# A change to a kernel

A Trainium2 kernel in raw Bass. Each change is traced through the code before it is run; then its result is given, and at the end why.

## The inputs

From the reference program:

~~~python
D_MODEL = 1024
BATCH = 1
SEQ = 2048
DEPTH = 1
D_MIX = D_MODEL
HG_HEADS = 4
HG_DK = 128
HG_DV = 128
HG_WIDTH = HG_HEADS * HG_DV
HG_CHUNK = 64
AT_HEADS = 8
AT_HEAD_DIM = 64
AT_WIDTH = AT_HEADS * AT_HEAD_DIM
DILATED_PATTERNS = ((128, 1), (512, 4), (2048, 16))
ATT_BLOCK = 128
ROPE_THETA = 10000.0
NORM_EPS = 1e-6
IN_SPLITS = (HG_HEADS * HG_DK, HG_HEADS * HG_DK, HG_WIDTH, HG_WIDTH,
             AT_WIDTH, AT_WIDTH, AT_WIDTH, AT_WIDTH)
IN_COLS = sum(IN_SPLITS)
kernel_name = "hgrn2_dilated_attn_parallel_hybrid"
_drawn_inputs = setup_inputs
def setup_inputs(seed: int = 0) -> dict:
    key = jax.random.key(seed)
    ks = jax.random.split(key, 8)
    x = jax.random.normal(ks[0], (BATCH, SEQ, D_MODEL), jnp.float32)
    norm_w = 1.0 + 0.02 * jax.random.normal(ks[1], (DEPTH, D_MODEL), jnp.float32)
    w_in = jax.random.normal(ks[2], (DEPTH, D_MODEL, IN_COLS), jnp.float32) * D_MODEL ** -0.5
    hgrn_lb_logits = 0.5 * jax.random.normal(ks[3], (DEPTH + 1, HG_HEADS * HG_DK), jnp.float32)
    hg_norm_w = 1.0 + 0.02 * jax.random.normal(ks[4], (DEPTH, HG_HEADS * HG_DV), jnp.float32)
    w_out = jax.random.normal(ks[5], (DEPTH, D_MIX, D_MODEL), jnp.float32) * D_MIX ** -0.5
    final_norm_w = 1.0 + 0.02 * jax.random.normal(ks[6], (D_MODEL,), jnp.float32)
    return {"x": x, "norm_w": norm_w, "w_in": w_in, "hgrn_lb_logits": hgrn_lb_logits,
            "hg_norm_w": hg_norm_w, "w_out": w_out, "final_norm_w": final_norm_w}
def setup_inputs(seed=0):
    import zlib
    import numpy as np
    out = dict(_drawn_inputs(seed))
    spreads = {}
    factors = {'norm_w': 4.613, 'hgrn_lb_logits': 2.71, 'hg_norm_w': 7.514, 'final_norm_w': 2.738}
    for name, (base, spread) in spreads.items():
        noise = np.random.default_rng([zlib.crc32(name.encode()), seed]).standard_normal(out[name].shape)
        drawn = base * np.exp(spread * noise) if base else spread * noise
        out[name] = __import__('jax').numpy.asarray(drawn.astype(out[name].dtype))
    for name, factor in factors.items():
        out[name] = (out[name] * factor).astype(out[name].dtype)
    return out
~~~

## The kernel

This version passes the check below. Parts that the changes do not touch are left out, as marked.

~~~python
import itertools
from contextlib import ExitStack
import numpy as np
import concourse.bass as bass
from concourse import mybir
F32 = mybir.dt.float32
F32R = mybir.dt.float32r
I32 = mybir.dt.int32
ALU = mybir.AluOpType
ACT = mybir.ActivationFunctionType
P = 128
SEQ, D = 2048, 1024
# ... lines 13 to 16 left out
AT_BLOCKS = AT_UNITS * 4
AT_TILES = AT_UNITS * 16
HG_PIECES = 4 * (2 * HG_UNITS + 3)
# ... lines 20 to 26 left out
PLAIN = 4
KEPT = 2
PAIRS = (TILES - PLAIN) // 2
BLOCKS_OF_PAIR = 7
PRODUCTS = 7
MX_SLOTS = 4
BLOCKS = 4
# ... lines 34 to 52 left out
        tiles = [("T", u, tile + i) for i in range(HG_TILES[u][b])]
# ... lines 54 to 79 left out
def filler_parts():
# ... lines 81 to 85 left out
    return [(kind, n, part) for kind, n in groups for part in range(PARTS)]
# ... lines 87 to 95 left out
def far_runs(tile):
    runs, kk, many = [], 0, tile // CH % BLOCKS + 1
    while kk < many:
        run = min(many - kk, FAR_SLOTS - far_slot(tile, kk) % FAR_SLOTS)
# ... lines 100 to 104 left out
def build(nc, x, w_groups, w_units, w_out, norm_w, gate_g, lb_logits, final_w, rope, near_mask, far_mask, tri_masks, out):
# ... lines 106 to 111 left out
    with ExitStack() as ctx:
# ... lines 113 to 115 left out
        def sem(name):
            return ctx.enter_context(nc.semaphore(name))
# ... lines 118 to 131 left out
        class Room:
            def __init__(self):
                self.at = 0
            def take(self, *shape):
# ... lines 136 to 141 left out
                elif len(shape) == 3:
# ... lines 143 to 222 left out
        T_RAW = (W_AT + 4096, W_AT, W_AT + 6144, W_AT + 2048)
        t_raw = [at(f"t_raw{i}", a, [4, 512]) for i, a in enumerate(T_RAW)]
# ... lines 225 to 243 left out
        def level_cols(l, i):
            first = (0, 256, 0, 256, 384)[l] + 64 * i
            return slice(first, first + 64)
# ... lines 247 to 256 left out
        x_landed0, x_landed1, xsq_done = sem("x_landed0"), sem("x_landed1"), sem("xsq_done")
        rstd_done, xn_done, xT_done = sem("rstd_done"), sem("xn_done"), sem("xT_done")
        un_done, uhi_done, ulo_done = sem("un_done"), sem("uhi_done"), sem("ulo_done")
        w_landed0, w_landed1, hi_done = sem("w_landed0"), sem("w_landed1"), sem("hi_done")
        lo_done, vz_ready, sig_done = sem("lo_done"), sem("vz_ready"), sem("sig_done")
        gate_done, gated, vg_stored0 = sem("gate_done"), sem("gated"), sem("vg_stored0")
        vg_stored1, q_ready, f_ready = sem("vg_stored1"), sem("q_ready"), sem("f_ready")
        sq_done, f_read, q_read = sem("sq_done"), sem("f_read"), sem("q_read")
        fk_ready, lev_ready, lev_mm = sem("fk_ready"), sem("lev_ready"), sem("lev_mm")
        lev_read, kt_mm, kt_read = sem("lev_read"), sem("kt_mm"), sem("kt_read")
        u_mm, st_ready, o_mm = sem("u_mm"), sem("st_ready"), sem("o_mm")
        osq_done, rs_done, out_done0 = sem("osq_done"), sem("rs_done"), sem("out_done0")
        out_done1, vg_loaded0, vg_loaded1 = sem("out_done1"), sem("vg_loaded0"), sem("vg_loaded1")
        out_stored0, out_stored1, cur_ready = sem("out_stored0"), sem("out_stored1"), sem("cur_ready")
        passed_sp, passed_dve, passed_pool = sem("passed_sp"), sem("passed_dve"), sem("passed_pool")
        lb_cur = sem("lb_cur")
        rs_half, dve_step, pool_step = sem("rs_half"), sem("dve_step"), sem("pool_step")
        a_ready, b_ready, z_ready = sem("a_ready"), sem("b_ready"), sem("z_ready")
        a_read, b_read, th_done = sem("a_read"), sem("b_read"), sem("th_done")
        z_done, roped, qk_hi = sem("z_done"), sem("roped"), sem("qk_hi")
        qk_lo, tab_landed = sem("qk_lo"), sem("tab_landed")
        ks_landed = [sem(f"ks_landed{h}") for h in range(2)]
        qd_landed = [sem(f"qd_landed{h}") for h in range(2)]
        mask_landed, s_ready, s_taken = sem("mask_landed"), sem("s_ready"), sem("s_taken")
        e_done, pt_mm, pt_near_far1 = sem("e_done"), sem("pt_mm"), sem("pt_near_far1")
        pt_far0, pv_mm, o_read = sem("pt_far0"), sem("pv_mm"), sem("o_read")
        nv_landed = [sem(f"nv_landed{s}") for s in range(NEAR_SLOTS)]
        fv_landed = [sem(f"fv_landed{s}") for s in range(2)]
        stat_stored, stat_landed, diff_done = sem("stat_stored"), sem("stat_landed"), sem("diff_done")
        exp_comb, wts_ready, wt_mm = sem("exp_comb"), sem("wts_ready"), sem("wt_mm")
        wt_read, comb_added, comb_done = sem("wt_read"), sem("comb_added"), sem("comb_done")
        comb_stored, wt_stored, wide_landed = sem("comb_stored"), sem("wt_stored"), sem("wide_landed")
        weighed, sin_done, k_first, k_second = sem("weighed"), sem("sin_done"), sem("k_first"), sem("k_second")
        wo_landed = [sem(f"wo_landed{s}") for s in range(8)]
        wo_hi_done, wo_lo_pool, wo_lo_dve = sem("wo_hi_done"), sem("wo_lo_pool"), sem("wo_lo_dve")
        fw_landed, mT_mm, mhi_done = sem("fw_landed"), sem("mT_mm"), sem("mhi_done")
# ... lines 293 to 299 stand in the diff
        xr_landed = [sem(f"xr_landed{i}") for i in range(MX_SLOTS)]
        mx_landed = [sem(f"mx_landed{i}") for i in range(MX_SLOTS)]
        at_landed = [sem(f"at_landed{i}") for i in range(AT_SLOTS)]
        x_landed = [x_landed0, x_landed1, sem("x_landed2"), sem("x_landed3")]
        w_landed = [w_landed0, w_landed1]
        w_first = [sem("w_first2"), sem("w_first3")]
        vg_stored = [vg_stored0, vg_stored1]
        vg_loaded = [vg_loaded0, vg_loaded1]
        out_stored = [out_stored0, out_stored1]
        fill = filler_parts()
        AHEAD = 12
        def fillers(tile, first, many):
            at_ = AHEAD + 6 * tile + first
            return fill[at_:at_ + many]
        def dst_of(piece):
            if piece < HG_PIECES:
                n, i = divmod(piece, 4)
                s = n % 2 if n <= 2 * HG_UNITS + 1 else 0
                return w_hi[s][:, 2 * i:2 * i + 2, :], w_lo[s][:, 2 * i:2 * i + 2, :], stage[piece % 2][:, :, :]
            if piece < HG_PIECES + 2:
                kind, half = 2, piece - HG_PIECES
            else:
                kind, half = divmod((piece - HG_PIECES - 2) % 6, 2)
            st_ = stage[piece % 2][:, :, :].rearrange("p a b -> p (a b)").rearrange("p (k c) -> p k c", k=4)
            rows = slice(4 * half, 4 * half + 4)
            if kind == 2:
                return z_hi[:, rows, :], z_lo[:, rows, :], st_
            cols = slice(P * kind, P * kind + P)
            return w_hi[1][:, rows, cols], w_lo[1][:, rows, cols], st_
        def gather_keys(queue, n, heads=(0, 1)):
            cols = slice((n % BLOCKS) * BT, (n % BLOCKS + 1) * BT)
            for h in heads:
                for z in range(2):
                    queue.dma_start(ks[h][64 * z:64 * z + 64, cols].bitcast(F32),
                                    turned[z][64 + 32 * h:96 + 32 * h, :, :].bitcast(F32)).then_inc(ks_landed[h], 16)
        def first_raw(i):
# ... lines 336 to 342 left out
        def unit_pieces(v):
            first = HG_PIECES + 2 + 6 * (v - 1)
            return range(first, first + 6)
# ... lines 346 to 348 left out
        def _(sp):
# ... lines 350 to 398 left out
            for kind, u, i in HG_STEPS:
# ... lines 400 to 402 left out
                elif kind == "G":
                    load_piece(2 * u + 2, i)
                elif kind == "H":
                    load_piece(2 * u + 3, i)
                elif kind == "Z":
# ... lines 408 to 414 left out
                elif kind == "T":
# ... lines 416 to 440 left out
            def load_far(T):
                v, t = divmod(T, TILES)
                for kk, many in far_runs(T):
                    z = far_slot(T, kk) % FAR_SLOTS
                    src = v_dram[v // 2, kk * BT:(kk + many) * BT, (v % 2) * P:(v % 2 + 1) * P]
                    sp.dma_start(far_v[:, z:z + many, :], src.rearrange("(k m c) n -> c m k n", c=CH, m=P)[T % CH])\
# ... lines 447 to 557 left out
            def load_inputs(t):
                after(mT_mm, t - PLAIN + 1)
                load_mixed(t)
                after(mlo_done, t - PLAIN + 1)
# ... lines 562 to 569 left out
            load_inputs(PLAIN)
            load_inputs(PLAIN + 1)
            load_rows(PLAIN)
            load_rows(PLAIN + 1)
            load_inputs(PLAIN + 2)
            store(0)
            load_inputs(PLAIN + 3)
            store(1)
            store(2)
            load_rows(PLAIN + 2)
# ... lines 580 to 582 left out
            load_rows(PLAIN + 3)
            for p in range(2, PAIRS):
                first = PLAIN + 2 * p
# ... lines 586 to 588 left out
                after(comb_stored, 16 * (AT_BLOCKS - 3 + first // CH))
                for t in (first, first + 1):
# ... lines 591 to 593 left out
                for t in (first, first + 1):
                    load_attended(t)
                for t in (first, first + 1):
                    store(t - MX_SLOTS)
                for t in (first, first + 1):
# ... lines 599 to 604 left out
        def _(pe):
# ... lines 606 to 640 left out
            def idle_transposes(many):
                for _ in range(many):
# ... lines 643 to 671 left out
            def scan_block(u, b, beside):
# ... lines 673 to 678 left out
                for l, (ka, qa) in enumerate(level_ops):
                    for c in range(CH):
                        later = qa[:, c * P:(c + 1) * P].rearrange("p (n s h) -> p n s h", s=2, h=4 << l)[:, :, 1, :] if 0 < l < COMPACT else None
                        for z in range(1 if l >= COMPACT else 2):
# ... lines 683 to 685 left out
                            elif l < COMPACT:
# ... lines 687 to 714 left out
            for at_, (kind, u, b) in enumerate(HG_STEPS):
# ... lines 716 to 719 left out
                elif kind == "M":
# ... lines 721 to 726 left out
                elif kind == "O":
                    read_out(u, b)
                elif kind == "T" and (kind, u, b) not in started:
                    run(value_tile(u, b))
            def filler_matmuls(kind, n, part):
                v, b = divmod(n, BLOCKS)
                bk = bank[filler_bank(kind, n)]
                if part == 0:
# ... lines 735 to 740 left out
                    elif kind == "B":
# ... lines 742 to 757 left out
                k = part
# ... lines 759 to 761 left out
                if k == KT_N - 1:
                    last.then_inc({"A": a_ready, "B": b_ready, "Z": z_ready}[kind], 1)
                yield last
            def filler(kind, n, part):
                for _ in filler_matmuls(kind, n, part):
                    pass
            def output_matmuls(t, half, k):
                if k == 0:
# ... lines 770 to 775 left out
                    elif t == 1:
                        pe.wait_ge(hsum_done, half + 1)
                    elif t == 2:
# ... lines 779 to 790 left out
            def between(T, first, many):
                if T <= AT_TILES - 4:
                    return itertools.chain.from_iterable(filler_matmuls(*f) for f in fillers(T, first, many))
                at_ = 6 * (T - (AT_TILES - 3)) + first - 2
                return itertools.chain.from_iterable(output_matmuls(*f) for f in out_fill[max(at_, 0):at_ + many])
            def mixed_transposes(t):
# ... lines 797 to 799 left out
                elif t == 1:
                    pe.wait_ge(z_done, AT_BLOCKS)
                elif t < 4:
# ... lines 803 to 810 left out
            for kind in "AB":
                for part in range(PARTS):
                    filler(kind, 0, part)
            for t in range(TILES):
                run(phase1_tile(DENSE + 1, t, "dense"))
            for kind, n, part in fill[0:AHEAD]:
                filler(kind, n, part)
# ... lines 818 to 953 left out
            def pair_transposes(p):
                first = PLAIN + 2 * p
                for t in (first, first + 1):
                    pe.wait_ge(mx_landed[t % MX_SLOTS], 16 * (t // MX_SLOTS + 1))
                if p == 0:
                    pe.wait_ge(mlo_done, PLAIN)
# ... lines 960 to 962 left out
                for t in (first, first + 1):
# ... lines 964 to 977 left out
            def pair_products(p):
# ... lines 979 to 981 left out
                if p == 0:
                    pe.wait_ge(hsum_done, 2 * PLAIN - 2)
                elif p == 1:
                    pe.wait_ge(hsum_done, 2 * PLAIN)
# ... lines 986 to 1010 left out
            for t in range(1, PLAIN):
                if t + 1 < PLAIN:
                    mixed_transposes(t + 1)
                for half in range(1 if t == 1 else 0, 2):
                    if t == PLAIN - 1 and half == 1:
# ... lines 1016 to 1022 left out
        def _(act):
            def split_hi(n, i, slot):
                if not (isinstance(n, int) and n == 0):
                    act.wait_ge(w_landed[i % 2], n * 32 + 16 * (i // 2))
                elif i < 2:
# ... lines 1028 to 1067 left out
            for kind, u, b in HG_STEPS:
# ... lines 1069 to 1072 left out
                elif kind == "W":
# ... lines 1074 to 1076 left out
                elif kind == "P":
# ... lines 1078 to 1080 left out
                elif kind == "K":
# ... lines 1082 to 1086 left out
                elif kind == "M":
# ... lines 1088 to 1090 left out
                elif kind == "O":
# ... lines 1092 to 1098 left out
                elif kind == "T":
# ... lines 1100 to 1136 left out
                act.wait_ge(pv_mm, T)
                nc.scalar.copy(pT[2][:, 0:g + 1, :].rearrange("p a b -> p (a b)"), bank[4][:, 0:P * (g + 1)]).then_inc(pt_near_far1, 1)
            def take_output(T):
                n, j = divmod(T, CH)
                act.wait_ge(pv_mm, T + 2 if j == 0 else T + 1)
                if T == 0:
                    act.wait_ge(vg_stored[0], (DENSE + 2) * 128)
                    act.wait_ge(vg_stored[1], (DENSE + 2) * 128)
                act.wait_ge(weighed, 2 * n)
                half = 2 * P * (T % 2)
                nc.scalar.copy(o_nf[:, :, j * P:(j + 1) * P], bank[6][:, half:half + 2 * P].rearrange("p (f t) -> p f t", f=2)).then_inc(o_read, 1)
            def exp_differences(n):
                act.wait_ge(diff_done, n + 1)
                nc.scalar.activation(ea[:, :, :], ea[:, :, :], ACT.Exp)
                nc.scalar.activation(eb[:, :, :], eb[:, :, :], ACT.Exp).then_inc(exp_comb, 1)
            def load_out_weights(j):
                act.wait_ge(z_ready, AT_BLOCKS - 3 + j // 4)
                rows = slice(2 * (j % 4), 2 * (j % 4) + 2)
                nc.scalar.dma_start(wo_raw[j // 4][:, rows, :], w_out[j // 4, :, rows, :]).then_inc(wo_landed[j], 16)
            def load_quarter(i):
                k_half, n_half = ((0, 0), (1, 1), (0, 1), (1, 0))[i]
                nc.scalar.dma_start(t_raw[i][:, :, :], w_out[n_half, :, 4 * k_half:4 * k_half + 4, :]).then_inc(t_landed[i], 16)
            def out_weights_hi(j):
                act.wait_ge(wo_landed[j], 16)
                rows = slice(2 * (j % 4), 2 * (j % 4) + 2)
                nc.scalar.copy(wo_hi[j // 4][:, rows, :], wo_raw[j // 4][:, rows, :]).then_inc(wo_hi_done, 1)
            def mixed_hi(t):
                act.wait_ge(at_landed[t % AT_SLOTS], 16 * (t // AT_SLOTS + 1))
                if t >= 2:
                    act.wait_ge(y_ready, 2 * (t - 1))
                nc.scalar.copy(mT_hi[t % 2][:, 4:8, :], at_in[t % AT_SLOTS][:, :, :])
                act.wait_ge(mT_mm, t + 1)
                nc.scalar.copy(mT_hi[t % 2][:, 0:4, :].rearrange("p a b -> p (a b)"), turn_bank(t)[:, :]).then_inc(mhi_done, 1)
            for T in range(AT_TILES + 1):
                n, i = divmod(T, CH)
# ... lines 1172 to 1177 stand in the diff
                    gather_keys(nc.scalar, n + 1, (0,))
                if T < AT_TILES:
                    exps(T, 0)
                if T >= 1:
                    take_far1(T - 1)
                if T < AT_TILES:
                    exps(T, 1)
                if n in (AT_BLOCKS - 3, AT_BLOCKS - 2):
                    load_out_weights(4 * (n - AT_BLOCKS + 3) + i)
                if 1 <= n < AT_BLOCKS and i == weights_step(n) - 1:
                    exp_differences(n - 1)
                if i == 1 and n + 1 < AT_BLOCKS:
                    queries_keys_hi(n + 1)
                if i == 2 and g != 3:
                    act.wait_ge(qk_lo, n + 2)
                    gather_keys(nc.scalar, n + 1, (0,))
                if T == AT_TILES - 3:
                    mixed_hi(1)
                if i == (0 if n == AT_BLOCKS - 1 else 2) and T < AT_TILES:
                    act.wait_ge(z_ready, n + 1)
                    if 1 <= n < AT_BLOCKS - 1:
                        act.wait_ge(comb_done, n)
                    nc.scalar.activation(gate_of(n), bank[filler_bank("Z", n)][:, :], ACT.Tanh, scale=0.5).then_inc(th_done, 1)
                for z in {0: (T - 1,), 1: (), 2: (T - 2, T - 1), 3: (T - 1,)}[i]:
                    if z >= 0:
                        take_output(z)
                if v + 1 < AT_UNITS and (g, i) in ((1, 3), (2, 0), (3, 2)):
                    z = ((1, 3), (2, 0), (3, 2)).index((g, i))
                    if z < 2:
                        act.wait_ge((a_ready, b_ready)[z], 4 * v + 4)
                    else:
                        act.wait_ge(z_ready, 4 * v + 4)
                    split_unit_hi(unit_pieces(v + 1)[2 * z])
                    split_unit_hi(unit_pieces(v + 1)[2 * z + 1])
                if T == AT_TILES - 4:
# ... lines 1213 to 1221 stand in the diff
                            2 * z + 2 if z < PLAIN else PRODUCTS * ((z - PLAIN) // 2) + 6 + z % 2)
                if z >= 1:
# ... lines 1224 to 1231 stand in the diff
                if name == "A11":
                    act.wait_ge(mT_mm, first + 2)
                    if p >= 1:
                        act.wait_ge(product_done, PRODUCTS * (p - 1) + 1)
                    src = turn_bank(first)[:, :].rearrange("p (a b) -> p a b", a=4)
                elif name in ("A12", "A22"):
                    t = first if name == "A12" else first + 1
                    act.wait_ge(at_landed[t % AT_SLOTS], 16 * (t // AT_SLOTS + 1))
                    if p >= 1:
                        act.wait_ge(product_done, PRODUCTS * (p - 1) + {"A12": 4, "A22": 7}[name])
                    elif name == "A22":
                        act.wait_ge(y_ready, 2 * PLAIN)
                    src = at_in[t % AT_SLOTS][:, :, :]
                else:
                    if name in ("S1", "S2"):
                        act.wait_ge(sum_made, 2 * p + {"S1": 1, "S2": 2}[name])
                    else:
                        act.wait_ge(diff_made, 2 * p + {"S3": 1, "S4": 2}[name])
                    src = parts[name][2][:, :, :]
                nc.scalar.copy(parts[name][0][:, :, :], src).then_inc(part_hi, 1)
            mixed_hi(2)
            square(0)
# ... lines 1254 to 1266 stand in the diff
                more = p + 1 < PAIRS
                if more:
                    half_hi(p + 1, "A11")
                act.wait_ge(product_done, PRODUCTS * p + 2)
                if p >= 1:
                    act.wait_ge(taken, PRODUCTS * (p - 1) + 5)
                else:
                    act.wait_ge(fin_stored[0], 16)
                nc.scalar.copy(p5_copy, pair_banks(p)[2][:, :]).then_inc(p5_kept, 1)
                if more:
                    for name in ("S1", "S2", "A12", "S3"):
                        half_hi(p + 1, name)
                square(PLAIN + 2 * p)
                if more:
                    half_hi(p + 1, "S4")
                square(PLAIN + 2 * p + 1)
                if more:
                    half_hi(p + 1, "A22")
        @block.gpsimd
        def _(pool):
            def split_lo(n, i, slot):
                pool.wait_ge(hi_done, n * 4 + (i + 1))
                raw = first_raw(i) if isinstance(n, int) and n == 0 else stage[i % 2][:, :, :]
                nc.gpsimd.tensor_tensor(w_lo[slot][:, 2 * i:2 * i + 2, :], raw,
                                        w_hi[slot][:, 2 * i:2 * i + 2, :].bitcast(F32), ALU.subtract)\
                    .then_inc(lo_done, 1)
            def split_unit_lo(piece):
                hi, lo, raw = dst_of(piece)
                pool.wait_ge(hi_done, piece + 1)
                nc.gpsimd.tensor_tensor(lo, raw, hi.bitcast(F32), ALU.subtract).then_inc(lo_done, 1)
            def phase1_tile(U, t, beside):
                z = vg_tile[t % 2][:, P:GC]
                if not (isinstance(U, int) and U >= HG_UNITS):
                    pool.wait_ge(sig_done, U * 16 + (t + 1))
                    nc.gpsimd.tensor_tensor(z, z, sg_tile[t % 2][:, :], ALU.mult).then_inc(gate_done, 1)
# ... lines 1302 to 1330 left out
            for kind, u, b in HG_STEPS:
# ... lines 1332 to 1335 left out
                elif kind == "V":
                    split_lo(2 * u + 2, b, 0)
                elif kind == "W":
                    split_lo(2 * u + 3, b, 1)
                elif kind == "K":
# ... lines 1341 to 1349 left out
                elif kind == "O":
# ... lines 1351 to 1359 left out
                elif kind == "T":
# ... lines 1361 to 1365 left out
            def keys_first(n, pieces):
                pool.wait_ge(lo_done, pieces)
                if n == AT_BLOCKS - 1:
                    pool.wait_ge(wo_lo_pool, 1)
                if n >= 3:
                    pool.wait_ge(comb_done, n - 2)
                if n >= 2:
                    pool.wait_ge(wts_ready, n - 1)
                pool.wait_ge(sin_done, n + 1)
                nc.gpsimd.tensor_tensor(r1[64:128, :].rearrange("p (c m) -> p c m", c=CH), classes(t1[64:128, :]), classes(t3[64:128, :]),
                                        ALU.subtract).then_inc(k_first, 1)
            def keys_second(n):
                pool.wait_ge(b_read, n + 1)
                pool.wait_ge(k_first, n + 1)
                nc.gpsimd.tensor_tensor(t3[64:128, :].rearrange("p (c m) -> p c m", c=CH), classes(t1[64:128, :]), classes(t2[64:128, :]),
                                        ALU.add).then_inc(k_second, 1)
                pool.wait_ge(k_second, n + 1)
            def combine(n):
                pool.wait_ge(wide_landed, 32 * (n + 1))
                pool.wait_ge(o_read, 4 * (n + 1))
                nc.gpsimd.tensor_tensor(wide[:, 0, :], wide[:, 0, :], o_nf[:, 0, :], ALU.mult).then_inc(weighed, 1)
                far = wide[:, 1, :].rearrange("p (m c) -> p m c", c=CH)
                nc.gpsimd.tensor_tensor(far, far, o_nf[:, 1, :].rearrange("p (c m) -> p m c", c=CH), ALU.mult).then_inc(weighed, 1)
                pool.wait_ge(weighed, 2 * n + 2)
                nc.gpsimd.tensor_tensor(wide[:, 0, :], wide[:, 0, :], wide[:, 1, :], ALU.add).then_inc(comb_added, 1)
                pool.wait_ge(z_done, n + 1)
                pool.wait_ge(comb_added, n + 1)
                nc.gpsimd.tensor_tensor(wide[:, 0, :], wide[:, 0, :], gate_of(n), ALU.mult).then_inc(comb_done, 1)
            keys_first(0, HG_PIECES)
            keys_second(0)
            split_unit_lo(HG_PIECES)
            split_unit_lo(HG_PIECES + 1)
            split = HG_PIECES + 2
            def out_weights_lo(j):
                pool.wait_ge(wo_hi_done, j + 1)
# ... lines 1401 to 1414 stand in the diff
                if v + 1 < AT_UNITS and (g, i) in ((2, 0), (2, 1), (3, 3)):
                    z = ((2, 0), (2, 1), (3, 3)).index((g, i))
                    if z == 1:
                        keys_second(n + 1)
                    split_unit_lo(unit_pieces(v + 1)[2 * z])
                    split_unit_lo(unit_pieces(v + 1)[2 * z + 1])
                    split += 2
                if i == 0 and n + 1 < AT_BLOCKS:
                    keys_first(n + 1, split)
                if i == 1 and n + 1 < AT_BLOCKS and not (v + 1 < AT_UNITS and g == 2):
                    keys_second(n + 1)
                if i == weights_step(n) and n >= 1:
                    combine(n - 1)
                for j in {AT_TILES - 10: (0,), AT_TILES - 7: (2,), AT_TILES - 6: (4,), AT_TILES - 4: (6,)}.get(T, ()):
                    out_weights_lo(j)
            nc.gpsimd.memset(o_half[:, :], -0.5).then_inc(pool_step, 1)
            own += 1
            def inverse_rms(t):
                nonlocal own
                pool.wait_ge(hsq_done, t + 1)
                nc.gpsimd.tensor_scalar(ms_f[:, t:t + 1], ms_f[:, t:t + 1], 1.0 / D, EPS, ALU.mult, ALU.add).then_inc(pool_step, 1)
                own += 1
                pool.wait_ge(pool_step, own)
                nc.gpsimd.tensor_tensor(rs_f[:, t:t + 1], ms_f[:, t:t + 1], o_half[:, :], ALU.pow).then_inc(frs_done, 1)
            def difference(p, name):
                t = PLAIN + 2 * p + (1 if name == "S3" else 0)
                pool.wait_ge(sum_made, 2 * p + 2)
                if p >= 1:
                    pool.wait_ge(product_done, PRODUCTS * (p - 1) + {"S3": 5, "S4": 6}[name])
                else:
                    pool.wait_ge(y_ready, 2 * PLAIN - 2)
# ... lines 1446 to 1457 stand in the diff
            combine(AT_BLOCKS - 1)
            for p in range(PAIRS):
                if p + 1 < PAIRS:
                    difference(p + 1, "S3")
                inverse_rms(PLAIN + 2 * p)
                if p + 1 < PAIRS:
                    difference(p + 1, "S4")
                inverse_rms(PLAIN + 2 * p + 1)
        @block.vector
        def _(dve):
            count = [0]
            def tick(ins):
                count[0] += 1
                ins.then_inc(dve_step, 1)
                return count[0]
            def settle(upto=None):
                dve.wait_ge(dve_step, upto or count[0])
            def restart():
                settle()
                dve.sem_clear(dve_step)
                count[0] = 0
            def tt(dst, a_, b_, op=ALU.mult):
                return nc.vector.tensor_tensor(dst, a_, b_, op)
            def low_parts(t):
                dve.wait_ge(uhi_done, t + 1)
                tt(u_lo[:, :, t * P:(t + 1) * P], un[t % 2], u_hi[:, :, t * P:(t + 1) * P].bitcast(F32),
                   ALU.subtract).then_inc(ulo_done, 1)
            dve.wait_ge(const_ready, 17)
            for step in range(TILES + 2):
                t = step - 1
                if step == 2:
                    low_parts(0)
                if 0 <= t < TILES:
                    dve.wait_ge(xT_done, t + 1)
                    if t >= 2:
# ... lines 1493 to 1507 left out
                if step == 2:
# ... lines 1509 to 1511 left out
                    nc.vector.tensor_tensor(lb_in, lb_in, lb_tmp[:, None, :].to_broadcast([P, 2, HG_UNITS]),
                                            ALU.subtract).then_inc(lb_step, 1)
# ... lines 1514 to 1536 left out
            def hg_part():
                for kind, u, b in HG_STEPS:
                    if kind == "N" and u > 0:
                        restart()
                    elif kind == "P":
# ... lines 1542 to 1544 left out
                    elif kind == "L":
# ... lines 1546 to 1615 left out
                    elif kind == "M":
# ... lines 1617 to 1619 left out
                        for l in range(LEVELS):
# ... lines 1621 to 1630 left out
                            elif l < COMPACT:
                                h = 4 << l
                                sel = tri[:, l:l + 1, 0:P // 2].to_broadcast([P, CH, P // 2])
                                into = st.rearrange("p c (n s h) -> p c n s h", s=2, h=h)[:, :, :, 1, :]
                                last = nc.vector.copy_predicated(into, sel.rearrange("p c (n h) -> p c n h", h=h),
                                                                 src.rearrange("p c (n h) -> p c n h", h=h))
                            else:
                                for z in range(2):
                                    into = st.rearrange("p (i z) t -> p z i t", z=2)[:, z]
                                    if l == COMPACT:
                                        tick(nc.vector.tensor_copy(into[0:32, :, 32:64], src[64 * z:64 * z + 32, :, 0:32]))
                                        last = nc.vector.tensor_copy(into[64:96, :, 96:128], src[64 * z + 32:64 * z + 64, :, 32:64])
                                    else:
                                        last = nc.vector.tensor_copy(into[0:64, :, 64:128], src[64 * z:64 * z + 64, :, :])
# ... lines 1645 to 1660 left out
                    elif kind == "Z":
# ... lines 1662 to 1683 left out
            def rope_first(n):
                dve.wait_ge(b_ready, n + 1)
# ... lines 1686 to 1689 left out
                tick(tt(r1[0:64, :], t1[0:64, :], t3[0:64, :], ALU.subtract))
# ... lines 1691 to 1697 left out
            def queries_keys_lo(n):
                dve.wait_ge(qk_hi, n + 1)
                tt(turned[0][:, 1, :], r1[:, :], turned[0][:, 0, :].bitcast(F32), ALU.subtract)
                tt(turned[1][:, 1, :], t3[:, :], turned[1][:, 0, :].bitcast(F32), ALU.subtract).then_inc(qk_lo, 1)
            def lows(T, far):
# ... lines 1703 to 1705 left out
                for h in range(2):
                    first = 2 if j == 0 else 1
                    dve.wait_ge(s_ready, 3 * T + (2 + h if far else first))
# ... lines 1709 to 1722 left out
            def differences(n):
# ... lines 1724 to 1730 left out
                tick(tt(ea[:, :, :], top[:, :, :], near[:, :, 0:2], ALU.subtract))
                tt(eb[:, :, :], top[:, :, :], far[:, :, 0:2], ALU.subtract).then_inc(diff_done, 1)
# ... lines 1733 to 1746 left out
            def take_weights(n):
                dve.wait_ge(wt_mm, n + 1)
                if n >= 1:
                    dve.wait_ge(comb_stored, 16 * n)
                nc.vector.tensor_copy(wide[0:16, 1, 0:P], bank[5][0:16, 0:P]).then_inc(wt_read, 1)
            def out_weights_lo(j):
                dve.wait_ge(wo_hi_done, j + 1)
                rows = slice(2 * (j % 4), 2 * (j % 4) + 2)
                tt(wo_lo[j // 4][:, rows, :], wo_raw[j // 4][:, rows, :], wo_hi[j // 4][:, rows, :].bitcast(F32), ALU.subtract)\
                    .then_inc(wo_lo_dve, 1)
            def mixed_lo(t):
                dve.wait_ge(mhi_done, t + 1)
                tt(mT_lo[t % 2][:, 4:8, :], at_in[t % AT_SLOTS][:, :, :], mT_hi[t % 2][:, 4:8, :].bitcast(F32), ALU.subtract)
                tt(mT_lo[t % 2][:, 0:4, :].rearrange("p a b -> p (a b)"), turn_bank(t)[:, :],
                   mT_hi[t % 2][:, 0:4, :].rearrange("p a b -> p (a b)").bitcast(F32), ALU.subtract).then_inc(mlo_done, 1)
            def residual(z, q):
                dve.wait_ge(y_ready, 2 * z + q + 1)
                dve.wait_ge(xr_landed[z % MX_SLOTS], 16 * (z // MX_SLOTS + 1))
                cols = slice(512 * q, 512 * q + 512)
                tt(sum_of(z)[:, cols], y_bank(z, q)[:, :], xr[z % MX_SLOTS][:, cols], ALU.add).then_inc(hsum_done, 1)
# ... lines 1767 to 1772 left out
            for T in range(AT_TILES):
# ... lines 1774 to 1779 left out
                if i == weights_step(n) and n >= 1:
                    take_weights(n - 1)
                if i == 1 and n + 1 < AT_BLOCKS:
                    rope_second(n + 1)
                if T == AT_TILES - 2:
                    mixed_lo(1)
                if i == 2 and n + 1 < AT_BLOCKS:
                    queries_keys_lo(n + 1)
                if T == AT_TILES - 3:
                    mixed_lo(0)
                if i == (1 if n == AT_BLOCKS - 1 else 3):
                    dve.wait_ge(th_done, n + 1)
                    nc.vector.scalar_tensor_tensor(out=gate_of(n), in0=gate_of(n), scalar=1.0, in1=bank[filler_bank("Z", n)][:, :],
                                                   op0=ALU.add, op1=ALU.mult).then_inc(z_done, 1)
                if i == 0 and n >= 2:
                    dve.wait_ge(stat_stored, 16 * (n - 1))
                lows(T, 0)
                if T >= 1:
                    take_far0(T - 1)
                lows(T, 1)
                if i == weights_step(n) - 1 and n >= 1:
                    differences(n - 1)
                if i == 0 and n + 1 < AT_BLOCKS:
                    rope_first(n + 1)
                if i == weights_step(n) - 1 and n >= 1:
                    mix_weights(n - 1)
                if T == AT_TILES - 2:
                    residual(0, 0)
                for j in {AT_TILES - 9: (1,), AT_TILES - 6: (3,), AT_TILES - 5: (5,), AT_TILES - 3: (7,)}.get(T, ()):
                    out_weights_lo(j)
            take_far0(AT_TILES - 1)
            residual(0, 1)
            def finished(z):
                dve.wait_ge(frs_done, z + 1)
                if z == 0:
                    dve.wait_ge(fw_landed, 16)
# ... lines 1816 to 1824 stand in the diff
            def attended(p, row):
                return at_in[(PLAIN + 2 * p + row) % AT_SLOTS][:, :, :]
            def first_sum(p):
                t = PLAIN + 2 * p + 1
                dve.wait_ge(mT_mm, t + 1)
                dve.wait_ge(at_landed[t % AT_SLOTS], 16 * (t // AT_SLOTS + 1))
                if p >= 1:
                    dve.wait_ge(product_done, PRODUCTS * (p - 1) + 2)
                tt(parts["S1"][2][:, :, :], turned_half(p, 1), attended(p, 1), ALU.add).then_inc(sum_made, 1)
            def second_sum(p):
                dve.wait_ge(sum_made, 2 * p + 1)
                if p >= 1:
                    dve.wait_ge(product_done, PRODUCTS * (p - 1) + 3)
                tt(parts["S2"][2][:, :, :], parts["S1"][2][:, :, :], turned_half(p, 0), ALU.subtract).then_inc(sum_made, 1)
            def half_lo(p, name):
                made = BLOCKS_OF_PAIR * p
                dve.wait_ge(part_hi, made + 1 + ("A11", "S1", "S2", "A12", "S3", "S4", "A22").index(name))
                if name == "S1":
                    dve.wait_ge(sum_made, 2 * p + 2)
                elif name == "S2":
                    dve.wait_ge(diff_made, 2 * p + 2)
                src = {"A11": turned_half(p, 0), "A12": attended(p, 0), "A22": attended(p, 1)}.get(name)
                if src is None:
                    src = parts[name][2][:, :, :]
                tt(parts[name][1][:, :, :], src, parts[name][0][:, :, :].bitcast(F32), ALU.subtract).then_inc(part_lo, 1)
            def take(p, row, half, add, product, order):
                t = PLAIN + 2 * p + row
                dve.wait_ge(product_done, PRODUCTS * p + product)
                if order in (1, 2, 4, 7):
                    dve.wait_ge(xr_landed[t % MX_SLOTS], 16 * (t // MX_SLOTS + 1))
                else:
                    dve.wait_ge(taken, PRODUCTS * p + {3: 1, 5: 4, 6: 2}[order])
                cols = xr[t % MX_SLOTS][:, 512 * half:512 * half + 512]
                tt(cols, add, cols, ALU.add).then_inc(taken, 1)
            def prepared_first(p):
                if p < PAIRS:
                    half_lo(p, "A11")
                    first_sum(p)
            mixed_lo(2)
            for q in range(2):
                residual(1, q)
            differences(AT_BLOCKS - 1)
# ... lines 1867 to 1898 stand in the diff
                    combination_lo(3, 4)
                    prepared_first(p + 1)
                if more:
                    second_sum(p + 1)
                    half_lo(p + 1, "S1")
                take(p, 0, 0, by, 4, 3)
                if more:
                    half_lo(p + 1, "A12")
                take(p, 1, 1, bx, 5, 4)
                dve.wait_ge(p5_kept, p + 1)
                take(p, 1, 1, p5_copy, 5, 5)
                if more:
                    half_lo(p + 1, "S3")
                take(p, 0, 1, bz, 6, 6)
                take(p, 1, 0, bx, 7, 7)
                if more:
                    half_lo(p + 1, "S2")
                    half_lo(p + 1, "S4")
            for z in (TILES - 2, TILES - 1):
                finished(z)
def constants():
    half = HD // 2
    inv = (np.float32(1.0) / np.power(np.float32(10000.0), np.arange(half, dtype=np.float32) / np.float32(half))).astype(np.float32)
    ang = (np.arange(SEQ, dtype=np.float32)[:, None] * inv[None, :]).astype(np.float32)
    rope = np.stack([np.cos(ang), np.sin(ang)], 0).astype(np.float32).reshape(2, BLOCKS, BT, half).transpose(1, 3, 0, 2)
    rope = np.concatenate([rope * np.float32(s) for s in (-(HD ** -0.5), -(HD ** -0.5), 1.0, 1.0)], 1)
    qi = np.arange(P)[:, None]
    dist = qi + P - np.arange(2 * P)[None, :]
    near = np.where((dist >= 0) & (dist <= 128), 0.0, -MASKED).astype(np.float32)
    near = near.reshape(P, 2, 32, CH).transpose(0, 1, 3, 2).reshape(P, 2 * P)
    step = qi + (CH - 1) * P - np.arange(BT)[None, :]
    times = ((step >= 0) & (step <= 128)).astype(np.int64) + ((step >= 0) & (step % 4 == 0))
    far = np.where(times > 0, -np.log(np.maximum(times, 1)), -MASKED).astype(np.float32)
    si, ti = np.arange(P)[:, None], np.arange(P)[None, :]
    tri = [(si // 8 == ti // 8) & (si <= ti)]
# ... lines 1934 to 1938 left out
def kernel(x, norm_w, w_in, hgrn_lb_logits, hg_norm_w, w_out, final_norm_w):
# ... lines 1940 to 1949 left out
    for v in range(AT_UNITS):
# ... lines 1951 to 1953 left out
        if v == 0:
            first = np.concatenate(kinds[:2], 1)
    groups += [tiles_of(w[:, 6, 0:2, :].reshape(D, GC)), tiles_of(first), tiles_of(w[:, 6, 2:4, :].reshape(D, GC))]
# ... lines 1957 to 1978 left out
~~~

## The check

Each version is built for the chip and then run in the instruction-level simulator with its race detector on. The run must end, and the outputs must be finite and agree with the reference within bounds. A version can fail by a data race, a semaphore race, a deadlock, NaN or inf, wrong values, a read of memory that it has not written, or a refusal by the build. The simulator fills memory that was never written with NaN and refuses most reads of bytes that still belong to an earlier tile.

## Change 1, to the kernel above

~~~diff
--- before.py
+++ after.py
@@ -293,7 +293,8 @@
         mlo_done, y_ready, hsum_done = sem("mlo_done"), sem("y_ready"), sem("hsum_done")
         hsq_done, frs_done, fin_done = sem("hsq_done"), sem("frs_done"), sem("fin_done")
         fin_stored = [sem("fin_stored0"), sem("fin_stored1")]
-        t_landed, t_made = [sem(f"t_landed{i}") for i in range(4)], sem("t_made")
+        t_landed = [sem(f"t_landed{i}") for i in range(4)]
+        t_pool, t_dve = sem("t_pool"), sem("t_dve")
         t_hi_done, t_lo_done = sem("t_hi_done"), sem("t_lo_done")
         part_hi, part_lo, sum_made, diff_made = sem("part_hi"), sem("part_lo"), sem("sum_made"), sem("diff_made")
         product_done, taken, p5_kept = sem("product_done"), sem("taken"), sem("p5_kept")
@@ -1172,6 +1173,10 @@
                 v, g = divmod(n, BLOCKS)
                 if T >= 1:
                     take_near(T - 1)
+                if T == AT_TILES:
+                    act.wait_ge(b_ready, AT_BLOCKS)
+                    for i in (0, 2):
+                        load_quarter(i)
                 if i == 3 and g == 3 and n + 1 < AT_BLOCKS:
                     act.wait_ge(s_ready, 3 * T + 3)
                     act.wait_ge(qk_lo, n + 2)
@@ -1213,9 +1218,8 @@
                     mixed_hi(0)
                 if AT_TILES - 10 <= T < AT_TILES - 2:
                     out_weights_hi(T - (AT_TILES - 10))
-            act.wait_ge(b_ready, AT_BLOCKS)
             act.wait_ge(z_ready, AT_BLOCKS)
-            for i in (0, 2, 1, 3):
+            for i in (1, 3):
                 load_quarter(i)
             def square(z):
                 act.wait_ge(taken if z >= PLAIN else hsum_done,
@@ -1224,8 +1228,8 @@
                     act.wait_ge(hsq_done, z)
                 h = sum_of(z)
                 nc.scalar.activation(hsq[:, :], h[:, :], ACT.Square, accum_out=ms_f[:, z:z + 1]).then_inc(hsq_done, 1)
-            def combination_hi(i, made):
-                act.wait_ge(t_made, made)
+            def combination_hi(i, made, many):
+                act.wait_ge(made, many)
                 nc.scalar.copy(t_hi[i][:, :, :], t_raw[i][:, :, :]).then_inc(t_hi_done, 1)
             def half_hi(p, name):
                 first = PLAIN + 2 * p
@@ -1254,13 +1258,13 @@
             exp_differences(AT_BLOCKS - 1)
             mixed_hi(3)
             square(1)
-            combination_hi(0, 1)
-            combination_hi(2, 2)
+            combination_hi(0, t_pool, 1)
+            combination_hi(2, t_dve, 1)
+            combination_hi(1, t_dve, 2)
             square(2)
-            combination_hi(1, 3)
+            combination_hi(3, t_pool, 2)
             for name in ("A11", "S1", "S2", "A12", "S3", "S4"):
                 half_hi(0, name)
-            combination_hi(3, 4)
             square(3)
             half_hi(0, "A22")
             for p in range(PAIRS):
@@ -1401,14 +1405,12 @@
                 rows = slice(2 * (j % 4), 2 * (j % 4) + 2)
                 nc.gpsimd.tensor_tensor(wo_lo[j // 4][:, rows, :], wo_raw[j // 4][:, rows, :], wo_hi[j // 4][:, rows, :].bitcast(F32),
                                         ALU.subtract).then_inc(wo_lo_pool, 1)
-            def combination(into, first, second, made):
+            def combination(into, first, second):
                 for i in (first, second):
                     pool.wait_ge(t_landed[i], 16)
-                if made > 1:
-                    pool.wait_ge(t_made, made - 1)
                 for k in range(4):
                     last = nc.gpsimd.tensor_tensor(t_raw[into][:, k, :], t_raw[first][:, k, :], t_raw[second][:, k, :], ALU.subtract)
-                last.then_inc(t_made, 1)
+                last.then_inc(t_pool, 1)
             for T in range(AT_TILES + 1):
                 n, i = divmod(T, CH)
                 v, g = divmod(n, BLOCKS)
@@ -1446,12 +1448,11 @@
                 nc.gpsimd.tensor_tensor(parts[name][2][:, :, :], at_in[t % AT_SLOTS][:, :, :], parts["S2"][2][:, :, :],
                                         ALU.subtract).then_inc(diff_made, 1)
             inverse_rms(0)
-            combination(0, 2, 0, 1)
+            combination(0, 2, 0)
             inverse_rms(1)
-            combination(2, 1, 2, 2)
-            combination(1, 1, 0, 3)
+            pool.wait_ge(t_dve, 2)
+            combination(3, 3, 1)
             inverse_rms(2)
-            combination(3, 3, 1, 4)
             difference(0, "S3")
             difference(0, "S4")
             inverse_rms(3)
@@ -1816,9 +1817,18 @@
                 h = sum_of(z)
                 nc.vector.scalar_tensor_tensor(out=h[:, :], in0=h[:, :], scalar=rs_f[:, z:z + 1], in1=fw[:, :],
                                                op0=ALU.mult, op1=ALU.mult).then_inc(fin_done, 1)
+            def combination(into, first, second):
+                dve.wait_ge(t_pool, 1)
+                dve.wait_ge(t_landed[1], 16)
+                if into == 1:
+                    dve.wait_ge(t_dve, 1)
+                tt(t_raw[into][:, :, :], t_raw[first][:, :, :], t_raw[second][:, :, :], ALU.subtract).then_inc(t_dve, 1)
             def combination_lo(i, order):
                 dve.wait_ge(t_hi_done, order)
-                dve.wait_ge(t_made, 4 if i == 1 else 3)
+                if i == 0:
+                    dve.wait_ge(t_dve, 2)
+                elif i == 1:
+                    dve.wait_ge(t_pool, 2)
                 tt(t_lo[i][:, :, :], t_raw[i][:, :, :], t_hi[i][:, :, :].bitcast(F32), ALU.subtract).then_inc(t_lo_done, 1)
             def turned_half(p, row):
                 return turn_bank(PLAIN + 2 * p + row)[:, :].rearrange("p (a b) -> p a b", a=4)
@@ -1867,32 +1877,34 @@
             finished(0)
             mixed_lo(3)
             mix_weights(AT_BLOCKS - 1)
+            combination(2, 1, 2)
             residual(2, 0)
+            combination(1, 1, 0)
             finished(1)
             residual(2, 1)
             combination_lo(0, 1)
-            residual(3, 0)
+            combination_lo(1, 3)
             half_lo(0, "A11")
             first_sum(0)
             second_sum(0)
             half_lo(0, "S1")
             half_lo(0, "A12")
+            residual(3, 0)
             finished(2)
-            residual(3, 1)
-            combination_lo(1, 3)
             for name in ("S3", "S2", "S4"):
                 half_lo(0, name)
-            take_weights(AT_BLOCKS - 1)
             for p in range(PAIRS):
                 more = p + 1 < PAIRS
                 bx, by, bz = (bk[:, :] for bk in pair_banks(p))
                 take(p, 0, 0, bx, 1, 1)
+                if p == 0:
+                    residual(PLAIN - 1, 1)
+                    combination_lo(2, 2)
+                    take_weights(AT_BLOCKS - 1)
                 half_lo(p, "A22")
                 for z in ((PLAIN - 1,) if p == 0 else (PLAIN + 2 * p - 2, PLAIN + 2 * p - 1)):
                     finished(z)
-                if p == 0:
-                    combination_lo(2, 2)
-                else:
+                if p >= 1:
                     prepared_first(p + 1)
                 take(p, 0, 1, bx, 3, 2)
                 if p == 0:
~~~

### Trace

1. The diff in order.
- `t_made` becomes `t_pool` and `t_dve`.
- ACT loads quarters 0 and 2 at `T == AT_TILES`, after `b_ready`. Quarters 1 and 3 follow the loop.
- `combination_hi` takes its semaphore as an argument. Conversion 1 moves before `square(2)`, and 3 before the half copies.
- Pool keeps combinations 0 and 3. DVE gets 2 and 1.
- `combination_lo` has new waits.
- DVE moves `combination_lo(1, 3)` earlier, and `residual(3, 0)`, `residual(3, 1)` and `take_weights` later.

2. Do the early loads overwrite live weights? `t_raw[0]` and `t_raw[2]` start at `W_AT + 4096` and `W_AT + 6144`. Each holds 4*512 = 2048 fp32 values, so the four quarters tile 8192 words without overlap. The old code waited for both `b_ready` and `z_ready` at `AT_BLOCKS`. At T = AT_TILES-4, ACT has n = AT_BLOCKS-1, i = 0, and runs `act.wait_ge(z_ready, n + 1)`. That is `z_ready >= AT_BLOCKS`, four trips before the new load. With the new `act.wait_ge(b_ready, AT_BLOCKS)`, both old conditions hold before quarters 0 and 2 are issued. The other tenants of these words are in omitted lines. For the printed guards, the overwrite is closed.

3. Values of the combinations. The old sequence was t0=t2-t0, t2=t1-t2, t1=t1-t0, t3=t3-t1.
- Pool `combination(0, 2, 0)` waits `t_landed[2]` and `t_landed[0]` at 16, and its last piece brings `t_pool` to 1.
- DVE `combination(2, 1, 2)` waits `t_pool >= 1` and `t_landed[1] >= 16`, and brings `t_dve` to 1. Quarter 2's landing is covered through Pool's wait.
- DVE `combination(1, 1, 0)` waits `t_dve >= 1`, reads the finished t0 and brings `t_dve` to 2.
- Pool waits `t_dve >= 2` and `t_landed[3]`, writes t3 and brings `t_pool` to 2.
The four formulas and their order are unchanged.

4. Can DVE start on t0 while some of Pool's four pieces are unfinished? Only the last carries the increment. The Trainium skill's GPSIMD reference says each core takes its own 16 partitions of every instruction and begins the next after finishing its share. It also says completion requires all eight cores. Completion of piece 3 therefore covers pieces 0 to 2 in every core. The pieces touch disjoint k, so none reads another's output.

5. In-place hazards. DVE writes t2 after Pool read it (`t_pool` 1). DVE writes t1 after its own read (`t_dve` 1). ACT reads t0 after `t_pool` 1, t2 after `t_dve` 1, t1 after `t_dve` 2 and t3 after `t_pool` 2, and nobody rewrites those values as combinations afterwards. If `t_lo[i]` shares words with `t_raw[i]`, lo 0 must follow combination 1, which reads t0: `dve.wait_ge(t_dve, 2)` does that. Lo 1 must follow Pool's read of t1: `dve.wait_ge(t_pool, 2)` does that. Lo 2 needs combination 2, waited before combination 1. Lo 3 is covered by ACT's `t_pool` wait behind `t_hi_done` 4. These hazards are ordered.

6. Counter order. ACT converts 0, 2, 1, 3, so `t_hi_done` is 1, 2, 3, 4. The calls are `(0, 1)`, `(1, 3)`, `(2, 2)` and `(3, 4)`, all matching. The low order remains 0, 1, 2, 3, so each `t_lo_done` value names the same matrix. Half-low order remains A11, S1, A12, S3, S2, S4, A22. Each new semaphore has one incrementing engine: Pool for `t_pool`, DVE for `t_dve`. No second incrementer can satisfy a wait.

7. Is there a cycle in the plain part? `residual(0, 1)` permits `square(0)`, then `inverse_rms(0)`, then Pool's first combination. DVE's `finished(0)` needs that rms and `fw_landed`. DVE reaches its combinations after `mixed_lo(3)`, whose ACT copy precedes `square(1)`. ACT's conversion 1 needs `t_dve` 2, which DVE issues before `residual(2, 1)`, so `square(2)` can later obtain `hsum_done` 6. Pool's `inverse_rms(1)` needs `square(1)` and `hsum_done` 4, supplied before. Pool's combination 3 comes before `inverse_rms(2)`. DVE's lo 1 waits for `t_pool` 2 and `t_hi_done` 3, and neither needs `first_sum`. No loop exists here.

8. Does moving `residual(3, 1)` behind product 1 block that product? DVE's first take waits `product_done >= 1`. PE's printed guard for p = 0 is `hsum_done >= 2 * PLAIN - 2` = 6, met by `residual(2, 1)`. The value 8 is requested only for p = 1. Product 1 uses A11: `half_hi` for the next pair guards A11 with product 1, and A22 with product 7. ACT's `square(3)` needs `hsum_done` 8 and stands before A22, but product 1 does not consume A22. ACT has already issued A11 through S4. After take 1, DVE runs `residual(3, 1)`, ACT passes `square(3)`, and A22 follows. The product's remaining waits are in omitted lines, so no unseen dependency is assumed.

9. Does the first take have its rows? It waits `xr_landed[0] >= 32`. SP prints `load_rows(PLAIN)` and `load_rows(PLAIN + 1)` before `store(0)`, so rows 4 and 5 are not placed behind output 3. `finished(2)` still precedes the take, so `store(2)` can progress.

10. PSUM lifetime. `residual(3, 1)` reads `y_bank(3, 1)` later. Pair 1's `hsum_done` 8 is the printed guard for the last plain banks, while pair 0 asks for 6, consistent with pair 0 reusing only the earlier banks. The bank mapping is omitted. `take_weights` reads `bank[5]` after take 1. It still precedes `half_lo(0, "A22")`, as before, and the old place was already after the low S4 half. PE's guard for bank 5 is omitted, so no printed collision follows.

11. Final block and tail. Delayed `take_weights` still increments `wt_read` before `finished(3)`. Pool reaches its last `combine` after `inverse_rms(3)`, which needs `square(3)`, which step 8 releases. Lo 2 comes after take 1 but before the take of product 5, and product 1 comes before it on PE. The earlier writes of `t_hi[1]`, `t_hi[3]` and `t_lo[1]` depend on omitted addresses; the printed lines give no overlap.

12. Operands are legal: DVE subtracts two SBUF tensors of [128, 4, 512] over all partitions, both starting at partition 0. One extra semaphore is added to the roughly 150 counted.

13. Forecast: no printed line yields a failure. The riskiest new access is the late read of `y_bank(3, 1)` after product 1. It rests on PE's guards of 6 for pair 0 and 8 for pair 1. The in-place combinations close through `t_dve` 2 and `t_pool` 2. The residual risk is in omitted bank and buffer aliases. The version is expected to pass.

Verdict before the run: it passes the check (chance of passing: 75 in 100).

### Result

The version deadlocked.

~~~text
DeadlockException: Deadlock detected!
simulate(): machine quiescent with 9 timeline(s) still parked — deadlock:
  Core 0: ACT is stuck at I-12964 (DMACopy, kernel.py:334): qk_lo (Sem164) is 16 and must be >= 18. Everything found on this core that adds to it has run; DVE I-17881 (TensorTensor, kernel.py:1481) is the last in program order.
  Core 0: DVE is stuck at I-18021 (TensorTensor, kernel.py:1481): mhi_done (Sem213) is 2 and must be >= 3. ACT I-12979 (TensorCopy, kernel.py:1170) would add 1, but comes 10 instructions after I-12964, where ACT is stuck; 1 more instruction would add to it.
  Core 0: PL is stuck at I-14093 (TensorScalarPtr, kernel.py:1437): hsq_done (Sem217) is 0 and must be >= 1. ACT I-12981 (Activation, kernel.py:1230) would add 1, but comes 11 instructions after I-12964, where ACT is stuck; 15 more instructions would add to it.
  Core 0: PE is stuck at I-9991 (EventSemaphore, just before kernel.py:785): mlo_done (Sem214) is 2 and must be >= 3. DVE I-18022 (TensorTensor, kernel.py:1481) would add 1, but comes 1 instruction after I-18021, where DVE is stuck; 1 more instruction would add to it.
  Core 0: SP is stuck at I-1236 (DMACopy, kernel.py:424): hsum_done (Sem216) is 2 and must be >= 4. DVE I-18025 (TensorTensor, kernel.py:1481) would add 1, but comes 3 instructions after I-18021, where DVE is stuck; 5 more instructio
~~~

## Trying a fix

ACT is parked in `gather_keys` with `qk_lo` at 16, needing 18. Since the wait is `n + 2`, n is 16, the extra trip `T == AT_TILES`. There `divmod` gives i = 0 and g = 0, but the new `for i in (0, 2):` rebinds the trip's `i` and leaves it at 2. So `if i == 2 and g != 3` runs for a block that does not exist, and every adder to `qk_lo` has run. DVE, Pool and PE wait behind ACT's later copies and squares, and SP behind DVE; SP's line is cut. The output table would also choose `take_output(T - 2)` again. A repair must keep `i` at 0, so the quarters need their own name. The printed `i` loops in the combinations are function locals, and `for i in (1, 3):` follows the trips.

~~~diff
--- before.py
+++ after.py
@@ -1176,6 +1176,6 @@
                 if T == AT_TILES:
                     act.wait_ge(b_ready, AT_BLOCKS)
-                    for i in (0, 2):
-                        load_quarter(i)
+                    for quarter in (0, 2):
+                        load_quarter(quarter)
                 if i == 3 and g == 3 and n + 1 < AT_BLOCKS:
                     act.wait_ge(s_ready, 3 * T + 3)
~~~

With `i` still 0 on the last trip, ACT skips the gather, takes only output `T - 1` and reaches `mixed_hi(2)`; both early loads stay. The patch adds no count or space. A second fault may have been hidden, since the run stopped before the tail: PE's left-out guards may need `wt_read` before product 1, or a left-out alias may touch an early-written `t_hi` or `t_lo`. The printed orders show neither, so passing is more likely. Chance of passing: 72 in 100.

The patched version passed the check.

The run confirms that the rebound `i` was the whole obstacle: the tail finishes and neither risk named in the forecast, a guard on `wt_read` or an alias of `t_hi` or `t_lo`, both guesses at left-out lines, stops it. The patched version was not run on a chip. The patch cures the fault and gives up nothing: both early loads stay, with no wait added. No other printed place needs mending.

## Why change 1 failed

The rule is Python scoping plus an increment count in the code: a nested `for` has no scope of its own, and a wait that asks for more than all increments made can never pass. Before the change only `i = 0` on the extra trip kept `if i == 2 and g != 3:` from running there; the condition has no bound on `n`.

The wait is in the instruction stream and exceeds every increment made, so a chip would hang there too (not run).

The trace in hindsight. Step 2 went to the new block `if T == AT_TILES:` and tested only `W_AT` addresses and the `b_ready` and `z_ready` waits. It never asked what `for i in (0, 2):` does to `i`, although it had used i = 0 for trip AT_TILES-4 itself. It did not run the rest of trip AT_TILES.

Neighbours such as `if i == 1 and n + 1 < AT_BLOCKS:` carry the bound that the gather's condition lacks. The printed call of `queries_keys_lo(n + 1)` on DVE stands under `n + 1 < AT_BLOCKS`, which was the sign that `n + 2` could not be met. The call for block 0 is in left-out lines; the message gives the total, 16.

Step 7 declared "No loop exists here" while assuming that ACT leaves its T loop. No cycle was needed: one unreachable count suffices. Step 13 inherited that assumption. The increment orders in steps 3 and 6 agree with the printed code, and the patched version passed with them unchanged.

To carry over. When a block with its own `for` loop is inserted into an unrolled Python loop, check whether its variable is one that later lines of the same trip read, then run the rest of that trip with the value left behind and compare each wait with the last increment made.
